# A change to a kernel

A Trainium2 kernel in raw Bass. Each change is traced through the code before it is run; then its result is given, and at the end why.

## The inputs

From the reference program:

~~~python
D_MODEL = 1024
BATCH = 1
SEQ = 512
DEPTH = 1
CTX_LEN = 256
GRID_W = 64
RET_HEADS = 8
RET_DK = 64
RET_DV = 64
QK_WIDTH = RET_HEADS * RET_DK
RET_WIDTH = RET_HEADS * RET_DV
RET_CHUNK = 128
ROPE_PAIRS_PER_AXIS = RET_DK // 4
ROPE_BASE = 10000.0
FNET_GROUPS = 4
FNET_GROUP_DIM = 128
FNET_WIDTH = FNET_GROUPS * FNET_GROUP_DIM
MIX_WIDTH = RET_WIDTH + FNET_WIDTH
Q_OFF = 0
K_OFF = Q_OFF + QK_WIDTH
V_OFF = K_OFF + QK_WIDTH
G_OFF = V_OFF + RET_WIDTH
F_OFF = G_OFF + RET_WIDTH
IN_WIDTH = F_OFF + FNET_WIDTH
PEER_HEADS = 8
PEER_D_KEY = 256
PEER_N_KEYS = 128
PEER_N_EXPERTS = PEER_N_KEYS * PEER_N_KEYS
PEER_TOPK = 16
PEER_BLOCK = 128
N_MOD = 6
EPS = 1e-6
kernel_name = 'hybrid_retention_fnet_peer_dit_layer'
_drawn_inputs = setup_inputs
def setup_inputs(seed: int = 0) -> dict:
    key = jax.random.key(seed)
    ks = jax.random.split(key, 24)
    f32 = jnp.float32
    def nrm(k, shape, scale):
        return jax.random.normal(k, shape, f32) * scale
    def gain(k, shape):
        return 1.0 + 0.05 * jax.random.normal(k, shape, f32)
    base_decay = -(5.0 + jnp.arange(RET_HEADS, dtype=f32)) * np.float32(np.log(2.0))
    return {
        'x': nrm(ks[0], (BATCH, SEQ, D_MODEL), 1.0),
        'c': nrm(ks[1], (BATCH, D_MODEL), 1.0),
        'ctx': nrm(ks[2], (BATCH, CTX_LEN, D_MODEL), 1.0),
        'c_ctx': nrm(ks[3], (D_MODEL,), 1.0),
        'w_ada': nrm(ks[4], (DEPTH, D_MODEL, N_MOD * D_MODEL), 0.5 * D_MODEL ** -0.5),
        'b_ada': nrm(ks[5], (DEPTH, N_MOD * D_MODEL), 0.01),
        'norm_pre_mix': gain(ks[6], (DEPTH, D_MODEL)),
        'norm_post_mix': gain(ks[7], (DEPTH, D_MODEL)),
        'w_in': nrm(ks[8], (DEPTH, D_MODEL, IN_WIDTH), D_MODEL ** -0.5),
        'ret_decay_fwd': base_decay[None, :] + nrm(ks[9], (DEPTH, RET_HEADS), 0.05),
        'ret_decay_bwd': base_decay[None, :] + nrm(ks[10], (DEPTH, RET_HEADS), 0.05),
        'ret_norm_gain': gain(ks[11], (DEPTH, RET_WIDTH)),
        'w_out': nrm(ks[12], (DEPTH, MIX_WIDTH, D_MODEL), MIX_WIDTH ** -0.5),
        'norm_pre_ffn': gain(ks[13], (DEPTH, D_MODEL)),
        'norm_post_ffn': gain(ks[14], (DEPTH, D_MODEL)),
        'peer_w_query': nrm(ks[15], (DEPTH, D_MODEL, PEER_HEADS * PEER_D_KEY), D_MODEL ** -0.5),
        'peer_sub_keys_1': nrm(ks[16], (DEPTH, PEER_N_KEYS, PEER_D_KEY // 2), (PEER_D_KEY // 2) ** -0.5),
        'peer_sub_keys_2': nrm(ks[17], (DEPTH, PEER_N_KEYS, PEER_D_KEY // 2), (PEER_D_KEY // 2) ** -0.5),
        'peer_u': nrm(ks[18], (DEPTH, PEER_N_EXPERTS, D_MODEL), D_MODEL ** -0.5),
        'peer_v': nrm(ks[19], (DEPTH, PEER_N_EXPERTS, D_MODEL), D_MODEL ** -0.5),
    }
def setup_inputs(seed=0):
    import zlib
    import numpy as np
    out = dict(_drawn_inputs(seed))
    spreads = {}
    factors = {'norm_post_ffn': 3.984}
    for name, (base, spread) in spreads.items():
        noise = np.random.default_rng([zlib.crc32(name.encode()), seed]).standard_normal(out[name].shape)
        drawn = base * np.exp(spread * noise) if base else spread * noise
        out[name] = jnp.asarray(drawn.astype(out[name].dtype))
    for name, factor in factors.items():
        out[name] = (out[name] * factor).astype(out[name].dtype)
    return out
~~~

## The kernel

This version passes the check below. Parts that the changes do not touch are left out, as marked.

~~~python
from contextlib import ExitStack
import math
import numpy as np
import concourse.bass as bass
from concourse import mybir
F32 = mybir.dt.float32
F32R = mybir.dt.float32r
U32 = mybir.dt.uint32
F16 = mybir.dt.float16
ALU = mybir.AluOpType
ACT = mybir.ActivationFunctionType
AX = mybir.AxisListType.X
P = 128
D = 1024
KC = D // P
N = 512
TB = N // P
NCTX = 256
CB = NCTX // P
GRID_W = 64
HEADS = 8
# ... lines 22 to 38 left out
KEEP = 2
# ... lines 40 to 100 left out
def gathers_at():
    used = [base + 5 * k // 4 for base, rows in zip((17, 31), SEARCH_ROWS[2:]) for k in range(sum(rows))]
    used += [PART_A - 6] * EARLY_ROWS + [b for b in range(PART_A, EB + V_ACT) for _ in range(act_rows(b))]
    first = []
# ... lines 105 to 124 left out
def build(nc, x, ctxt, cols, w_ada, w_in, w_out, w_q, keys, u_t, u_nat, v_nat, rope, fourier, ident_in,
          out, g_dram, w_dram, x2_dram):
    units = plan_units()
    n_units = len(units)
    es = ExitStack()
    with es:
        def sem(name):
            return es.enter_context(nc.semaphore(name))
        base = 16896
        K = 1024
# ... lines 135 to 143 left out
        rI = rB + 16 * K
        rS = rI + 16 * K
        small_at = [rS]
        def at(name, offset, shape, dt=F32):
            return nc.alloc_sbuf_tensor_at(name, [P] + shape, dt, offset=offset)
# ... lines 149 to 154 left out
        hT_hi = at("hT_hi", rA, [KC, N], F32R)
        hT_lo = at("hT_lo", rA + 16 * K, [KC, N], F32R)
# ... lines 157 to 161 left out
        xs = at("xs", rC, [TB, D])
# ... lines 163 to 176 left out
        xT = at("xT", rA + 16 * K, [KC, N])
        cxT = at("cxT", rB + 8 * K, [KC, NCTX])
# ... lines 179 to 197 left out
        cx = at("cx", rJ + 8 * K, [CB, D])
# ... lines 199 to 213 left out
        cT_hi = at("cT_hi", rB, [KC, NCTX], F32R)
        cT_lo = at("cT_lo", rB + 8 * K, [KC, NCTX], F32R)
# ... lines 216 to 240 left out
        x2_back = at("x2_back", rI, [TB, D])
# ... lines 242 to 244 left out
        ident = small("ident", [P])
# ... lines 246 to 252 left out
        mod_a = small("mod_a", [KC, 2])
        mod_b = small("mod_b", [2 * KC, 2])
        mod_t = small("mod_t", [2 * KC, 2])
        ss = small("ss", [16])
        rs = small("rs", [8])
# ... lines 258 to 260 left out
        ck_pos = small("ck_pos", [2, CB])
        ck_dec = small("ck_dec", [2, CB, HEADS])
# ... lines 263 to 274 left out
        ids = small("ids", [PICKS], U32)
        sp_w = small("sp_w", [PICKS])
        sp_act = small("sp_act", [PICKS])
# ... lines 278 to 283 stand in the diff
        y_banks = ps[:].rearrange("p (t h) n -> p t (h n)", h=2)
        wide = y_banks[:, TB - 1, :]
        eq = ps[:, 2:6, :].rearrange("p b n -> p (b n)").rearrange("p (h k a) -> p h k a", h=PH, k=TOPK)
        cols_in, ident_ld, x_in, cx_in = sem("cols_in"), sem("ident_ld"), sem("x_in"), sem("cx_in")
# ... lines 288 to 292 left out
        ada_used, split_hi, split_lo, split_used = (
            sem("ada_used"), sem("split_hi"), sem("split_lo"), sem("split_used"))
# ... lines 295 to 301 stand in the diff
        xn_done = sem("xn_done")
        tr_done, full_done, full_hi, full_lo = sem("tr_done"), sem("full_done"), sem("full_hi"), sem("full_lo")
# ... lines 304 to 343 left out
        def unit_src(n):
            kind, c0, j = units[n]
            src = dram_k[kind].rearrange("(c p) n -> p c n", p=P)
            if kind == "q":
                return src[:, :, c0:c0 + P]
            return src[:, 2 * j:2 * j + 2, c0:c0 + W512]
# ... lines 350 to 375 left out
        def _(sp):
            def load_unit(n):
                if n >= RAW:
# ... lines 379 to 389 stand in the diff
                    sp.dma_start(x2[:], x.rearrange("(b p) d -> p b d", p=P)).then_inc(x_again, 16)
                if n == RAW:
                    sp.dma_start(rope_sb[:], rope).then_inc(tail_in, 16)
                    sp.dma_start(keys_sb[:], keys).then_inc(tail_in, 16)
                load_unit(n)
            sp.wait_ge(xn_done, 10)
            sp.dma_start(x2_dram.rearrange("(b p) d -> p b d", p=P), x2[:]).then_inc(x2_out, 16)
            def load_u(b):
                if b >= U_RING:
                    sp.wait_ge(u_lo, b - U_RING + 1)
                sp.dma_start(blk_raw[b % U_RING][:], u_t[b:b + 1, :, :].rearrange("a p n -> p (a n)"),
                             ).then_inc(blk_in[b % U_RING], 16)
            def store_w(chunk, piece):
                e = EB // CHUNK_STEPS
                dst = w_dram[chunk:chunk + 1, :, :].rearrange("a p n -> p (a n)")
                sp.dma_start(dst[:, piece * (e * CHUNK):(piece + 1) * (e * CHUNK)],
                             w_stage[:, chunk % 2, piece * e:(piece + 1) * e, :].rearrange("p b t -> p (b t)"),
                             ).then_inc(w_stored[chunk % 2], 16)
            def load_v(b):
                if b >= U_RING:
                    sp.wait_ge(v_lo, b - U_RING + 1)
                else:
                    sp.wait_ge(u_lo, EB - U_RING + b + 1)
                sp.dma_start(blk_raw[b % U_RING][:], v_nat[b * P:(b + 1) * P, :]).then_inc(blk_in[b % U_RING], 16)
            sp.wait_ge(split_lo, n_units - 3)
            load_u(0)
            sp.wait_ge(split_lo, n_units - 2)
            load_u(1)
            sp.wait_ge(x2_out, 16)
# ... lines 419 to 421 left out
            for b in range(EB):
# ... lines 423 to 427 left out
                for _ in range(b >= PART_END or q is not None and q >= CHUNK_STEPS):
                    if stored < CHUNKS * CHUNK_STEPS:
                        if stored % CHUNK_STEPS == 0:
                            sp.wait_ge(w_evac, 2 * CHUNK_STEPS * (stored // CHUNK_STEPS + 1))
# ... lines 432 to 434 left out
            for half in range(2):
                sp.wait_ge(w_stored[half], 16 * CHUNK_STEPS * (CHUNKS // 2))
            for b in range(U_RING, EB):
                load_v(b)
            sp.dma_start(x2_back[:], x2_dram.rearrange("(b p) d -> p b d", p=P)).then_inc(x2_in, 16)
            for i, tb in enumerate(FIN_ORDER):
                for h in range(2):
                    part = slice(h * 512, h * 512 + 512)
                    sp.wait_ge(fin_done, 2 * i + h + 1)
                    sp.dma_start(out.rearrange("(b p) d -> p b d", p=P)[:, tb, part], fin[:, tb, part]).then_inc(out_done, 16)
            sp.wait_ge(out_done, 32 * TB)
        @block.gpsimd
        def _(pool):
# ... lines 448 to 453 left out
            pool.iota(ck_pos[:, 0, :], [[-P, CB]], base=NCTX - 1, channel_multiplier=-1,
                      allow_small_or_imprecise_dtypes=True).then_inc(iotas, 1)
            pool.iota(ck_pos[:, 1, :], [[P, CB]], base=0, channel_multiplier=1,
# ... lines 457 to 468 left out
            pool.memset(row_start[:, 0:1], 0.0).then_inc(iotas, 1)
            for i0, i1, at0, width in ((1, 4, 16, 8), (4, 8, 40, 4), (8, 16, 56, 1)):
# ... lines 471 to 477 stand in the diff
                g, kc = divmod(u, KC)
                pool.dma_start(part_w[u % PART_RING][:], w_ada[kc * P:(kc + 1) * P, (2 + g) * D:(3 + g) * D],
# ... lines 480 to 506 left out
        def _(act):
            act.dma_start(colp[:], cols).then_inc(cols_in, 16)
            act.dma_start(ident[:], ident_in).then_inc(ident_ld, 16)
# ... lines 510 to 513 left out
            act.wait_ge(silu_done, 1)
            act.activation(csil_r[:, :, 0:2], csil[:, :, 0:2], ACT.Copy).then_inc(silu_done, 1)
            def squares(srcs, first):
# ... lines 517 to 538 stand in the diff
                    act.wait_ge(ada_used, ADA_WHOLE + 1)
                act.activation(ada_hi[kc][:, cols], ada_w[kc][:, cols], ACT.Copy).then_inc(ada_r, 1)
            take_x(0)
# ... lines 542 to 555 left out
            def round_unit(n):
# ... lines 557 to 562 left out
                elif s in (18, 19):
                    act.wait_ge(*unit_used(s - 2))
                elif s >= SPLIT:
                    act.wait_ge(*unit_used(s - SPLIT))
                act.activation(ws_hi[slot(s)][:], raw[:, n % RAW, :], ACT.Copy).then_inc(split_hi, 1)
            def take_piece(p):
# ... lines 569 to 571 left out
                for tb in (2, 3, 0, 1) if p == 2 else range(TB):
                    src = ps[:, x_banks[p][tb], :]
                    dst = [k_sb[:, tb, :], v_sb[:, tb, :], (low if tb < 2 else up_hi)[:, tb % 2, :], q_sb[:, tb, :]][p]
                    act.activation(dst, src, ACT.Copy).then_inc(proj_taken, 1)
                for cb in range(CB if p < 2 else 0):
# ... lines 577 to 582 stand in the diff
                           ACT.Copy).then_inc(rows_out, 1)
            act.wait_ge(ada_done, 1)
            act.activation(mod_rows[0:4, D:3 * 512], ps[0:4, 2, :], ACT.Copy).then_inc(rows_out, 1)
            for p in range(n_proj):
                for j in range(4):
                    if p == n_proj - 1 and j == 2:
                        act.wait_ge(expo_done, HEADS)
                        act.activation(mask[:], mask[:], ACT.Exp).then_inc(mask_done, 1)
                        take_piece(p - 1)
                    if p or j:
                        round_unit(4 * p + j)
                    if p == 0:
                        for kc in range(2 * j, 2 * j + 2):
                            round_full(xT[:, kc, :], hT_hi[:, kc, :], 2 * kc)
                            round_full(cxT[:, kc, :], cT_hi[:, kc, :], 2 * kc + 1)
                if 0 < p < n_proj - 1:
                    take_piece(p - 1)
                if p == 0:
                    act.activation(lgt[:, 0, :], colp[:, C_DECP:C_END], ACT.Exp).then_inc(lg_act, 1)
                if p == 1:
# ... lines 603 to 605 left out
                    act.activation(tab_hi[:], tab_raw[:], ACT.Copy).then_inc(dft_r, 1)
# ... lines 607 to 619 left out
            def take_pair(m):
                act.wait_ge(qk_tr, m + 1)
                act.activation((kT if m < 4 else qT)[:, m % 4, :], ps[:, m % 4, :], ACT.Copy).then_inc(qk_taken, 1)
# ... lines 623 to 628 left out
            def round_y(g):
                for t in range(2):
# ... lines 631 to 633 left out
                    act.activation(y_hi[:, g % 2, t, 0:FT], ps[:, 2 * g + t, 0:FT], ACT.Copy).then_inc(y_r, 1)
            def round_four(g):
                act.wait_ge(dft2_done, g + 1)
                act.activation(four_hi[:, g, 0:HALF], ps[:, 2 * g, 0:HALF], ACT.Copy)
                act.activation(four_hi[:, g, HALF:N], ps[:, 2 * g, N - 1:HALF - 1:-1], ACT.Copy).then_inc(four_r, 1)
# ... lines 639 to 646 left out
            def square(c2):
# ... lines 648 to 650 left out
                act.activation(ret_sq[:, c2 % 2, :], ps[:, 2 * c2 + 1, :], ACT.Square).then_inc(rsq_done, 1)
            def root_ret(c2):
                act.wait_ge(rms_done, c2 + 1)
                act.activation(ret_rs[:, c2, :], ret_rs[:, c2, :], ACT.Sqrt).then_inc(rrt_done, 1)
            def round_ret(c2):
                act.wait_ge(mixr_done, c2 + 1)
                act.activation(ret_hi[:, c2, :], mix_r[:, c2, :], ACT.Copy).then_inc(ret_r, 1)
            def take_gain(i):
                act.wait_ge(gg_sum, i + 1)
                act.activation((gg_last if i // 2 else gg_mix)[:, i % 2 * 512:i % 2 * 512 + 512], ps[:, GAIN_BANKS[i], :],
                               ACT.Copy).then_inc(gg_step, 1)
# ... lines 662 to 683 left out
            def square_y(tb, h):
# ... lines 685 to 687 left out
                act.activation(junk2[:, 0, 0:512], ps[:, 2 * tb + h, :], ACT.Square,
                               accum_out=ss[:, 2 * tb + h:2 * tb + h + 1]).then_inc(ysq_done, 1)
            def root_y(tb):
                act.wait_ge(yms_done, tb + 1)
                act.activation(rs[:, tb:tb + 1], rs[:, tb:tb + 1], ACT.Sqrt, scale=1.0 / D).then_inc(yrt_done, 1)
            def square_x(tb):
                for h in range(2):
# ... lines 695 to 697 left out
                    act.activation(junk2[:, 1, 0:512], x2[:, tb, h * 512:h * 512 + 512], ACT.Square,
                                   accum_out=ss[:, 8 + 2 * tb + h:9 + 2 * tb + h]).then_inc(xsq_done, 1)
            def root_x(tb):
                act.wait_ge(xms_done, tb + 1)
                act.activation(rs[:, 4 + tb:5 + tb], rs[:, 4 + tb:5 + tb], ACT.Sqrt, scale=1.0 / D).then_inc(xrt_done, 1)
# ... lines 703 to 709 left out
                root_x(tb)
            take_gain(2)
            take_gain(3)
# ... lines 713 to 719 stand in the diff
                    last.then_inc(full_hi, 1)
                else:
                    act.wait_ge(full_done, full_count(m))
                    act.activation(hT_hi[:, m, :], full2[:, m, :], ACT.Copy).then_inc(full_hi, 1)
            def take_q(m):
# ... lines 725 to 727 left out
                act.activation(q_t[:, m % 2, :], ps[:, Q_BANKS[m % 2], :], ACT.Copy).then_inc(q_taken, 1)
# ... lines 729 to 733 left out
            def round_u(b, used, used_value):
                act.wait_ge(blk_in[b % U_RING], 16 * (b // U_RING + 1))
                act.wait_ge(used, used_value)
                act.activation(us_hi[u_slot(b)][:], blk_raw[b % U_RING][:], ACT.Copy).then_inc(u_hi, 1)
# ... lines 738 to 759 left out
            def take_w(q):
# ... lines 761 to 764 left out
                for r in range(2):
                    t0 = TOK_STEP * k + 4 * r
                    src = ps[:, 2 + r, :].rearrange("p (t b) -> p b t", t=4)
                    act.activation(w_stage[:, chunk % 2, :, t0:t0 + 4], src, ACT.Copy,
                                   scale=1.0 / W_SCALE).then_inc(w_evac, 1)
            def round_v(b):
# ... lines 771 to 779 left out
                act.activation(vs_hi[b % V_RING][:], blk_raw[b % U_RING][:], ACT.Copy).then_inc(v_hi, 1)
                act.wait_ge(coef_done, b + 1)
                act.activation(coef_hi[:, b % V_RING, :], coef[:, b % 2, :], ACT.Copy).then_inc(coef_r, 1)
# ... lines 783 to 819 left out
            for i, tb in enumerate(FIN_ORDER):
                for h in range(2):
# ... lines 822 to 826 left out
                    act.activation(fin_sq[:, 0:512], ps[:, 2 * tb + h, :], ACT.Square,
                                   accum_out=ss[:, 2 * tb + h:2 * tb + h + 1]).then_inc(ysq_done, 1)
                act.wait_ge(yms_done, TB + i + 1)
                act.activation(rs[:, tb:tb + 1], rs[:, tb:tb + 1], ACT.Sqrt, scale=1.0 / D).then_inc(yrt_done, 1)
        @block.vector
        def _(dve):
# ... lines 833 to 836 left out
            for tb in (2, 3):
                if tb == 3:
                    dve.wait_ge(ms_done, 1)
                dve.tensor_tensor_reduce(junk_x[:], xs[:, tb, :], xs[:, tb, :], 1.0, 0.0, ALU.mult, ALU.add,
                                         ss[:, tb:tb + 1]).then_inc(ms_done, 1)
            def scaled(i, t, first, count):
                dve.wait_ge(sq_done, 2 * i + 2)
                dve.wait_ge(ms_done, 2 + i)
                dve.tensor_scalar(ss[:, first:first + count], ss[:, first:first + count], 1.0 / D, EPS, ALU.mult,
                                  ALU.add).then_inc(ms_done, 1)
                dve.wait_ge(rt_done, i + 1)
                dve.reciprocal(rs[:, first:first + count], rs[:, first:first + count]).then_inc(rs_done, 1)
                dve.wait_ge(rs_done, i + 1)
                for tb in range(count):
# ... lines 851 to 857 stand in the diff
                ins.then_inc(lg_step, 1)
                dve.wait_ge(lg_step, steps[0])
            def modulation(bank, bada, gain):
                rows = ps[:, bank, 0:8 * KC].rearrange("p (c t) -> p c t", t=4)
                bias = colp[:, bada:bada + 2 * KC].unsqueeze(2).broadcast_to([P, 2 * KC, 2])
                dve.tensor_tensor(mod_t[:], rows[:, :, 0:2], bias, ALU.add).then_inc(mod_step, 1)
                dve.wait_ge(mod_step, 1)
                dve.tensor_tensor(mod_b[:], rows[:, :, 2:4], mod_t[:], ALU.add).then_inc(mod_step, 1)
                dve.wait_ge(mod_step, 2)
                dve.scalar_tensor_tensor(mod_a[:], mod_b[:, KC:2 * KC, :], 1.0,
# ... lines 868 to 892 stand in the diff
            def rest_unit(n):
# ... lines 894 to 911 stand in the diff
                    rest_of(lo[:, kc, :], t[:, kc, :], hi[:, kc, :], m)
            def add_parts(i):
                for u in part_group(i):
                    g, kc = divmod(u, KC)
                    dve.wait_ge(part_in[u % PART_RING], 16 * (u // PART_RING + 1))
                    if kc == 0:
                        dve.tensor_scalar(part_acc[g][:], part_w[u % PART_RING][:], csil[:, kc, 0:1], None,
                                          ALU.mult).then_inc(part_done, 1)
                    else:
                        dve.wait_ge(part_done, u)
                        dve.scalar_tensor_tensor(part_acc[g][:], part_w[u % PART_RING][:], csil[:, kc, 0:1],
                                                 part_acc[g][:], ALU.mult, ALU.add).then_inc(part_done, 1)
            for j in range(4):
                modulated(2 * j)
                modulated_rest(2 * j)
                modulated(2 * j + 1)
                modulated_rest(2 * j + 1)
                if j < 3:
                    rest_unit(j + 1)
            rsteps = [0]
            def rope(t, kind, tbs):
                for tb in tbs:
                    s = tb % 2
                    src = t[:, tb, :].rearrange("p (h a r) -> p h a r", h=HEADS, a=2)
                    one = rope_tmp[:, s, 0, :].rearrange("p (h a r) -> p h a r", h=HEADS, a=2)
# ... lines 937 to 941 left out
                    elif rsteps[0]:
                        dve.wait_ge(rope_step, rsteps[0])
                    for a in range(2):
                        dve.tensor_tensor(one[:, :, a, :], src[:, :, a, :], table(0), ALU.mult).then_inc(rope_step, 1)
                        dve.tensor_tensor(two[:, :, a, :], src[:, :, 1 - a, :], table(1 + a), ALU.mult).then_inc(rope_step, 1)
                    dve.wait_ge(rope_step, rsteps[0] + 4)
                    dve.tensor_tensor(t[:, tb, :], rope_tmp[:, s, 0, :], rope_tmp[:, s, 1, :], ALU.add).then_inc(rope_step, 1)
# ... lines 949 to 956 left out
            def weighted_context(d):
                for jb in range(CB):
# ... lines 959 to 985 left out
            for p in range(n_proj + 1):
                for j in range(4 if 0 < p < n_proj else 0):
# ... lines 988 to 998 left out
                    if p == 4 and j == 0:
                        dve.wait_ge(mod2_sum, 1)
                        dve.tensor_tensor(mod2[:].rearrange("p g c -> p (g c)"), ps[:, 4, 0:4 * KC],
                                          colp[:, C_BADA + 2 * KC:C_BADA + 6 * KC], ALU.add).then_inc(mod2_step, 1)
# ... lines 1003 to 1093 left out
            def mean_square(c2):
                dve.wait_ge(rsum_done, c2 + 1)
                dve.tensor_scalar(ret_rs[:, c2, :], ps[:, 6, :], 1.0 / DH, EPS, ALU.mult, ALU.add).then_inc(rms_done, 1)
# ... lines 1097 to 1161 left out
            def sum_y(tb):
                dve.wait_ge(ysq_done, 2 * tb + 2)
                dve.scalar_tensor_tensor(rs[:, tb:tb + 1], ss[:, 2 * tb:2 * tb + 1], D * EPS, ss[:, 2 * tb + 1:2 * tb + 2],
                                         ALU.add, ALU.add).then_inc(yms_done, 1)
            def sum_x(tb):
                dve.wait_ge(xsq_done, 2 * tb + 2)
                dve.scalar_tensor_tensor(rs[:, 4 + tb:5 + tb], ss[:, 8 + 2 * tb:9 + 2 * tb], D * EPS,
                                         ss[:, 9 + 2 * tb:10 + 2 * tb], ALU.add, ALU.add).then_inc(xms_done, 1)
                dve.wait_ge(xrt_done, tb + 1)
                dve.reciprocal(rs[:, 4 + tb:5 + tb], rs[:, 4 + tb:5 + tb]).then_inc(xrs_done, 1)
            def scaled_x(tb):
                dve.wait_ge(xrs_done, tb + 1)
                dve.tensor_scalar(xn2[:, tb, :], x2[:, tb, :], rs[:, 4 + tb:5 + tb], None, ALU.mult).then_inc(xn_done, 1)
            dve.wait_ge(x_again, 16)
            dve.wait_ge(gg_step, 2)
            for tb in range(TB):
# ... lines 1178 to 1183 left out
                dve.reciprocal(rs[:, tb:tb + 1], rs[:, tb:tb + 1]).then_inc(yrs_done, 1)
                dve.wait_ge(yrs_done, tb + 1)
                dve.wait_ge(y_scaled, 2 * tb + 2)
                for h in range(2):
                    part = slice(h * 512, h * 512 + 512)
                    dve.scalar_tensor_tensor(x2[:, tb, part], out_tmp[:, tb, part], rs[:, tb:tb + 1], x2[:, tb, part],
                                             ALU.mult, ALU.add).then_inc(x2_done, 1)
                if tb >= 2:
                    rest_unit(26 + tb)
                sum_x(tb)
# ... lines 1194 to 1200 stand in the diff
                    rest_unit(30)
                if m:
                    rest_of(hT_lo[:, m - 1, :], full2[:, m - 1, :], hT_hi[:, m - 1, :], 2 * KC + m - 1)
# ... lines 1204 to 1213 left out
            def round_of(count, op):
                step(dve.memset(guard[:], 0.0), False)
                for h in range(count):
                    step(op(h), h == count - 1)
            def top16(src, vals, idx, count, between):
                ops = (lambda h: dve.max(vals[h][:, 0:8], src[h]),
                       lambda h: dve.max_index(idx[h][:, 0:8], vals[h][:, 0:8], src[h]),
                       lambda h: dve.match_replace(src[h], vals[h][:, 0:8], src[h], NEG),
                       lambda h: dve.max(vals[h][:, 8:16], src[h]),
                       lambda h: dve.max_index(idx[h][:, 8:16], vals[h][:, 8:16], src[h]))
                for op in ops:
                    round_of(count, op)
# ... lines 1226 to 1236 left out
            for m in range(2 * PH):
                if m >= 3:
                    rest_unit(28 + m)
# ... lines 1240 to 1246 left out
            def search(tb, k, between):
                if tb not in TOP_ORDER[0:2]:
                    best_keys((tb,), (k,), [(h, a) for h in range(PH) for a in range(2)], between)
                first, second = tv[k][:, 0, :, :], tv[k][:, 1, :, :]
# ... lines 1251 to 1289 left out
            for i, tb in enumerate(TOP_ORDER):
                search(tb, i % 2, rows_between(SEARCH_ROWS[i]))
                if tb == TD:
                    dve.scalar_tensor_tensor(ids[:], picks[:, 0, tb, :], 128.0, picks[:, 1, tb, :], ALU.mult,
                                             ALU.add).then_inc(ids_done, 1)
# ... lines 1295 to 1297 left out
            dve.tensor_reduce(sm[:], picks[:, 2, :, :].rearrange("p b (h k) -> p (b h) k", h=PH), AX,
                              ALU.add).then_inc(soft_step, 1)
# ... lines 1300 to 1392 left out
            for i, tb in enumerate(FIN_ORDER):
# ... lines 1394 to 1400 left out
                dve.scalar_tensor_tensor(rs[:, tb:tb + 1], ss[:, 2 * tb:2 * tb + 1], D * EPS, ss[:, 2 * tb + 1:2 * tb + 2],
                                         ALU.add, ALU.add).then_inc(yms_done, 1)
                gained(1)
                dve.wait_ge(yrt_done, TB + i + 1)
                dve.reciprocal(rs[:, tb:tb + 1], rs[:, tb:tb + 1]).then_inc(yrs_done, 1)
                dve.wait_ge(yrs_done, TB + i + 1)
                dve.wait_ge(y_scaled, 2 * TB + 2 * i + 2)
                for h in range(2):
                    part = slice(h * 512, h * 512 + 512)
                    dve.scalar_tensor_tensor(fin[:, tb, part], fin[:, tb, part], rs[:, tb:tb + 1], x2_back[:, tb, part],
                                             ALU.mult, ALU.add).then_inc(fin_done, 1)
        @block.tensor
        def _(pe):
# ... lines 1414 to 1417 left out
            def keep_busy(count):
                for _ in range(count):
                    pe.matmul(ps[:, 7, :], ones[:], ones[:, 0:1].broadcast_to([P, 512]), start=True, stop=True)
# ... lines 1421 to 1426 left out
            def ada_split(kc):
                halves = ADA_HALVES if kc == KC - 1 else 1
                for half in range(halves):
# ... lines 1430 to 1437 left out
                                         start=False, stop=kc == KC - 1, skip_group_check=True)
                    if half < halves - 1:
# ... lines 1440 to 1454 stand in the diff
            ada_chunk(0)
            pe.wait_ge(ident_ld, 16)
# ... lines 1457 to 1468 left out
            pe.wait_ge(xt_taken, KC - 1)
            for ch in range(2 * KC):
                if ch % KC == 0:
# ... lines 1472 to 1479 stand in the diff
                return hi, lo
            def transpose_pair(m):
                if m >= 4:
                    pe.wait_ge(qk_taken, m - 3)
                for tb in range(TB):
                    src = (k_sb if m < 4 else q_sb)[:, tb, (m % 4) * P:(m % 4 + 1) * P]
                    last = pe.transpose(ps[:, m % 4, tb * P:(tb + 1) * P], src, ident[:])
                last.then_inc(qk_tr, 1)
            def sum_parts(first, last):
                if first == 0:
# ... lines 1490 to 1492 left out
                for u in range(first, last):
# ... lines 1494 to 1498 left out
            def states(d):
                pe.wait_ge(ckw_done, CB * (d + 1))
# ... lines 1501 to 1505 left out
                for c2 in range(PAIRS):
                    col = slice(c2 * P, (c2 + 1) * P)
                    for jb in range(CB):
                        pe.matmul(ps[:, 0, col], ck_w[d][:, jb, col], cv_sb[:, jb, col], start=jb == 0,
                                  stop=jb == CB - 1)
                for n in range(TB - 1):
                    for c2 in range(PAIRS):
                        col = slice(c2 * P, (c2 + 1) * P)
                        last = pe.matmul(ps[:, 1 + n, col], k_w[d][:, n, col],
                                         v_sb[:, n if d == 0 else TB - 1 - n, col], start=True, stop=True)
# ... lines 1516 to 1525 left out
            for p in range(n_proj):
                for j in range(4):
# ... lines 1528 to 1531 left out
                    hi, lo = unit_k(s)
                    rows_of = [(hT_hi, hT_lo, tb, x_banks[p][tb]) for tb in range(TB)]
                    rows_of += [(cT_hi, cT_lo, cb, c_banks[p][cb]) for cb in range(len(c_banks[p]))]
                    for kk in range(2 if p == 0 else 0):
                        kc = 2 * j + kk
# ... lines 1537 to 1542 stand in the diff
                    for r, (th, tl, tb, bank) in enumerate(rows_of if p else ()):
                        if j == 0 and bank_free[p][r]:
                            pe.wait_ge(proj_taken, bank_free[p][r])
# ... lines 1546 to 1552 left out
                        for kk in range(2):
                            kc = 2 * j + kk
                            if p == 4:
                                col = slice(tb * P, (tb + 1) * P)
                                last = split_mm(ps[:, bank, :], hi[:, kk, col], lo[:, kk, col], th[:, kc, :],
                                                tl[:, kc, :], kc == 0, kc == KC - 1)
                                continue
                            last = split_mm(ps[:, bank, :], th[:, kc, tb * P:(tb + 1) * P], tl[:, kc, tb * P:(tb + 1) * P],
                                            hi[:, kk, :], lo[:, kk, :], kc == 0, kc == KC - 1)
# ... lines 1562 to 1571 left out
            def dft1(g):
                col = slice(g * P, (g + 1) * P)
                for t in range(2):
                    bank = 2 * g + t
# ... lines 1576 to 1578 left out
                    if bank < 4:
                        pe.wait_ge(qk_taken, 5 + bank)
# ... lines 1581 to 1621 left out
            def outputs(c2):
                bank = ps[:, 2 * c2 + 1, :]
# ... lines 1624 to 1670 left out
            def out_part(s, tb, start, stop):
                half, j = OUT_UNITS[s - 20]
                hi, lo = unit_k(s)
# ... lines 1674 to 1726 left out
            def query_part(m, kc):
                s = 28 + m
                hi = ws_hi[slot(s)][:].rearrange("p (c n) -> p c n", c=KC)
                lo = ws_lo[slot(s)][:].rearrange("p (c n) -> p c n", c=KC)
# ... lines 1731 to 1759 left out
            def products(b, p, w, free):
# ... lines 1761 to 1763 left out
                hi = us_hi[w][:].rearrange("p (c n) -> p c n", c=KC)
                lo = us_lo[w][:].rearrange("p (c n) -> p c n", c=KC)
# ... lines 1766 to 1809 left out
            def mix_half(p, tb, half, start, stop):
                tok = slice(tb * P, (tb + 1) * P)
                col = slice(half * 512, half * 512 + 512)
# ... lines 1813 to 1864 left out
    return rope, np.ascontiguousarray(fourier.astype(f)), np.eye(P, dtype=f)
def layout(x, c, ctx, c_ctx, w_ada, b_ada, norm_pre_mix, norm_post_mix, w_in, ret_decay_fwd, ret_decay_bwd,
           ret_norm_gain, w_out, norm_pre_ffn, norm_post_ffn, peer_w_query, peer_sub_keys_1, peer_sub_keys_2,
           peer_u, peer_v):
    def col(a, n):
# ... lines 1870 to 1879 left out
    rope, fourier, ident = tables()
# ... lines 1881 to 1897 left out
~~~

## The check

Each version is built for the chip and then run in the instruction-level simulator with its race detector on. The run must end, and the outputs must be finite and agree with the reference within bounds. A version can fail by a data race, a semaphore race, a deadlock, NaN or inf, wrong values, a read of memory that it has not written, or a refusal by the build. The simulator fills memory that was never written with NaN and refuses most reads of bytes that still belong to an earlier tile.

## Change 1, to the kernel above

~~~diff
--- before.py
+++ after.py
@@ -278,6 +278,7 @@
         sp_coef = small("sp_coef", [PICKS])
         guard = small("guard", [1])
         junk = at("junk", rJ + 4 * K, [D])
+        junk_c = at("junk_c", rI + 8 * K, [D])
         full2 = at("full2", rI, [KC, N])
         junk2 = at("junk2", rB, [2, D])
         ps = es.enter_context(nc.psum_tensor("ps", [P, 8, 512], F32))
@@ -295,7 +296,7 @@
         iotas, silu_done, lg_step = sem("iotas"), sem("silu_done"), sem("lg_step")
         ada_done, rows_out, modc_done, part_done = sem("ada_done"), sem("rows_out"), sem("modc_done"), sem("part_done")
         mod2_sum, mod2_step, diag_done, gg_sum = sem("mod2_sum"), sem("mod2_step"), sem("diag_done"), sem("gg_sum")
-        xt_taken, ct_taken = sem("xt_taken"), sem("ct_taken")
+        xt_taken, ctr_done = sem("xt_taken"), sem("ctr_done")
         lg_act = sem("lg_act")
         mod_step = sem("mod_step")
         sq_done, ms_done, rt_done, rs_done = sem("sq_done"), sem("ms_done"), sem("rt_done"), sem("rs_done")
@@ -379,11 +380,13 @@
                     sp.wait_ge(split_lo, n - RAW + 1)
                 sp.dma_start(unit_dst(n), unit_src(n)).then_inc(raw_in[n % RAW], 16)
             sp.dma_start(xs[:], x.rearrange("(b p) d -> p b d", p=P)).then_inc(x_in, 16)
-            sp.dma_start(cx[:], ctxt.rearrange("(b p) d -> p b d", p=P)).then_inc(cx_in, 16)
             for kc in range(KC):
                 sp.dma_start(ada_w[kc][:], w_ada[kc * P:(kc + 1) * P, 0:2 * D]).then_inc(ada_in[kc], 16)
-            for n in range(n_units):
+            load_unit(0)
+            sp.dma_start(cx[:], ctxt.rearrange("(b p) d -> p b d", p=P)).then_inc(cx_in, 16)
+            for n in range(1, n_units):
                 if n == 8:
+                    sp.wait_ge(tr_done, KC)
                     sp.dma_start(tab_raw[:], fourier).then_inc(dft_in, 16)
                 if n == 20 + RAW:
                     sp.wait_ge(dft2_done, GROUPS)
@@ -471,7 +474,7 @@
                 pool.iota(row_start[:, i0:i1], [[width, i1 - i0]], base=at0, channel_multiplier=0,
                           allow_small_or_imprecise_dtypes=True).then_inc(iotas, 1)
             pool.iota(low_bits[:], [[0, 1]], base=15, channel_multiplier=0).then_inc(iotas, 1)
-            pool.wait_ge(tr_done, 2 * KC)
+            pool.wait_ge(ctr_done, KC)
             for u in range(parts):
                 if u >= PART_RING:
                     pool.wait_ge(part_done, u - PART_RING + 1)
@@ -517,22 +520,19 @@
                 for m, (src, bank) in enumerate(srcs):
                     if first + m:
                         act.wait_ge(sq_done, first + m)
-                    act.activation(junk[:], src, ACT.Square, accum_out=ss[:, bank:bank + 1]).then_inc(sq_done, 1)
+                    act.activation((junk_c if first else junk)[:], src, ACT.Square,
+                                   accum_out=ss[:, bank:bank + 1]).then_inc(sq_done, 1)
             act.activation(guard[:], csil[:, 0, 2:3], ACT.Sqrt)
             act.wait_ge(x_in, 16)
             squares([(xs[:, tb, :], tb) for tb in range(2)], 0)
             act.wait_ge(ms_done, 3)
             act.activation(rs[:, 0:TB], ss[:, 0:TB], ACT.Sqrt).then_inc(rt_done, 1)
-            act.wait_ge(cx_in, 16)
-            squares([(cx[:, tb, :], TB + tb) for tb in range(CB)], 2)
-            act.wait_ge(ms_done, 4)
-            act.activation(rs[:, TB:TB + CB], ss[:, TB:TB + CB], ACT.Sqrt).then_inc(rt_done, 1)
             def round_full(src, dst, m):
                 act.wait_ge(full_done, m + 1)
                 act.activation(dst, src, ACT.Copy).then_inc(full_hi, 1)
             def take_x(kc):
-                act.wait_ge(tr_done, 2 * kc + 1)
-                act.activation(xT[:, kc, :], ps[:, 4 + 2 * kc % 4, :], ACT.Copy).then_inc(xt_taken, 1)
+                act.wait_ge(tr_done, kc + 1)
+                act.activation(xT[:, kc, :], ps[:, 4 + kc % 4, :], ACT.Copy).then_inc(xt_taken, 1)
             def round_ada(kc, cols=slice(0, 2 * D)):
                 act.wait_ge(ada_in[kc], 16)
                 if kc == KC - 1:
@@ -577,6 +577,10 @@
                     src = ps[:, c_banks[p][cb], :]
                     act.activation([ck_sb, cv_sb][p][:, cb, :], src, ACT.Copy,
                                    scale=[DH ** -0.5, 1.0][p]).then_inc(proj_taken, 1)
+            act.wait_ge(cx_in, 16)
+            squares([(cx[:, tb, :], TB + tb) for tb in range(CB)], 2)
+            act.wait_ge(ms_done, 4)
+            act.activation(rs[:, TB:TB + CB], ss[:, TB:TB + CB], ACT.Sqrt).then_inc(rt_done, 1)
             round_unit(0)
             act.wait_ge(ada_used, KC)
             act.activation(mod_rows[0:4, 0:D], ps[0:4, 0:2, :].rearrange("p a n -> p (a n)"),
@@ -713,7 +717,7 @@
             round_unit(30)
             for m in range(KC):
                 if m in ACT_COLUMNS:
-                    act.wait_ge(tr_done, 2 * KC + m + 1)
+                    act.wait_ge(tr_done, KC + m + 1)
                     for dst in (full2[:, m, :], hT_hi[:, m, :]):
                         last = act.activation(dst, ps[:, X_BANKS[m], :], ACT.Identity, bias=mod2[:, 1, m:m + 1],
                                               scale=mod2_a[:, m:m + 1])
@@ -851,7 +855,6 @@
                     dve.tensor_scalar(t[:, tb, :], t[:, tb, :], rs[:, first + tb:first + tb + 1], None,
                                       ALU.mult).then_inc(xn_done, 1)
             scaled(0, xs, 0, TB)
-            scaled(1, cx, TB, CB)
             steps = [0]
             def lgs(ins):
                 steps[0] += 1
@@ -868,25 +871,14 @@
                                          colp[:, gain:gain + KC].unsqueeze(2).broadcast_to([P, KC, 2]),
                                          ALU.add, ALU.mult).then_inc(mod_step, 1)
                 dve.wait_ge(mod_step, 3)
-            def take_context(kc):
-                dve.wait_ge(tr_done, 2 * kc + 2)
-                dve.tensor_copy(cxT[:, kc, :], ps[:, 4 + (2 * kc + 1) % 4, 0:NCTX]).then_inc(ct_taken, 1)
             def rest_ada(kc, half=0, cols=slice(0, 2 * D)):
                 dve.wait_ge(ada_r, kc - ADA_WHOLE + 1 + half)
                 dve.tensor_tensor(ada_lo[kc][:, cols], ada_w[kc][:, cols], ada_hi[kc][:, cols].bitcast(F32),
                                   ALU.subtract).then_inc(ada_l, 1)
-            for kc in range(4):
-                take_context(kc)
-            rest_ada(2)
-            rest_ada(3)
-            take_context(4)
-            take_context(5)
-            for kc in range(4, KC - 1):
+            for kc in range(2, KC - 1):
                 rest_ada(kc)
             for half in range(ADA_HALVES):
                 rest_ada(KC - 1, half, slice(half * D, half * D + D))
-            take_context(6)
-            take_context(7)
             dve.wait_ge(ada_done, 1)
             dve.wait_ge(rows_out, 1)
             dve.tensor_copy(mod_rows[0:4, 3 * 512:2 * D], ps[0:4, 3, :]).then_inc(rows_out, 1)
@@ -894,18 +886,22 @@
                 dve.wait_ge(split_hi, n + 1)
                 dve.tensor_tensor(ws_lo[slot(n)][:], raw[:, n % RAW, :], ws_hi[slot(n)][:].bitcast(F32),
                                   ALU.subtract).then_inc(split_lo, 1)
+            scaled(1, cx, TB, CB)
             rest_unit(0)
             dve.wait_ge(modc_done, 1)
             modulation(4, C_BADA, C_NPM)
             def rest_of(dst, src, hi, m):
                 dve.wait_ge(full_hi, m + 1)
                 dve.tensor_tensor(dst, src, hi.bitcast(F32), ALU.subtract).then_inc(full_lo, 1)
+            def context_bank(kc):
+                return ps[:, 6 + kc // 2 % 2, kc % 2 * NCTX:kc % 2 * NCTX + NCTX]
             def modulated(kc):
-                for m, t in ((2 * kc, xT), (2 * kc + 1, cxT)):
-                    if kc == 0:
+                for m, src, t in ((2 * kc, xT[:, kc, :], xT), (2 * kc + 1, context_bank(kc), cxT)):
+                    if m == 0:
                         dve.wait_ge(xt_taken, KC)
-                        dve.wait_ge(ct_taken, KC)
-                    dve.tensor_scalar(t[:, kc, :], t[:, kc, :], mod_a[:, kc, m % 2:m % 2 + 1],
+                    if m % 2:
+                        dve.wait_ge(ctr_done, kc // 2 * 2 + 2)
+                    dve.tensor_scalar(t[:, kc, :], src, mod_a[:, kc, m % 2:m % 2 + 1],
                                       mod_b[:, kc, m % 2:m % 2 + 1], ALU.mult, ALU.add).then_inc(full_done, 1)
             def modulated_rest(kc):
                 for m, t, hi, lo in ((2 * kc, xT, hT_hi, hT_lo), (2 * kc + 1, cxT, cT_hi, cT_lo)):
@@ -1194,7 +1190,7 @@
             scaled_x(TB - 1)
             for m in range(KC + 1):
                 if m < KC and m not in ACT_COLUMNS:
-                    dve.wait_ge(tr_done, 2 * KC + m + 1)
+                    dve.wait_ge(tr_done, KC + m + 1)
                     dve.tensor_scalar(full2[:, m, :], ps[:, X_BANKS[m], :], mod2_a[:, m:m + 1], mod2[:, 1, m:m + 1],
                                       ALU.mult, ALU.add).then_inc(full_done, 1)
                 if m == 3:
@@ -1440,15 +1436,22 @@
                         last.then_inc(ada_used, 1)
                 last.then_inc(ada_used if kc < KC - 1 else ada_done, 1)
             def transposed(kc):
-                for m in (2 * kc, 2 * kc + 1):
-                    if m < 2:
-                        pe.wait_ge(xn_done, (TB, TB + CB)[m])
-                    if m >= 4:
-                        pe.wait_ge(ct_taken if m % 2 else xt_taken, kc - 1)
-                    for tb in range(CB if m % 2 else TB):
-                        src = (cx if m % 2 else xs)[:, tb, kc * P:(kc + 1) * P]
-                        last = pe.transpose(ps[:, 4 + m % 4, tb * P:(tb + 1) * P], src, ident[:])
-                    last.then_inc(tr_done, 1)
+                if kc == 0:
+                    pe.wait_ge(xn_done, TB)
+                if kc >= 4:
+                    pe.wait_ge(xt_taken, kc - 3)
+                for tb in range(TB):
+                    last = pe.transpose(ps[:, 4 + kc % 4, tb * P:(tb + 1) * P], xs[:, tb, kc * P:(kc + 1) * P], ident[:])
+                last.then_inc(tr_done, 1)
+            def context_transposed(kc):
+                if kc == 0:
+                    pe.wait_ge(xn_done, TB + CB)
+                if kc >= 4:
+                    pe.wait_ge(full_done, 4 * (kc // 2 - 1))
+                for cb in range(CB):
+                    col = kc % 2 * NCTX + cb * P
+                    last = pe.transpose(ps[:, 6 + kc // 2 % 2, col:col + P], cx[:, cb, kc * P:(kc + 1) * P], ident[:])
+                last.then_inc(ctr_done, 1)
             pe.wait_ge(iotas, 2)
             keep_busy(WARM)
             pe.wait_ge(silu_done, 1)
@@ -1472,8 +1475,8 @@
                     pe.wait_ge(rows_out, 1 if ch == 0 else 3)
                 last = pe.transpose(ps[:, 4, 4 * ch:4 * ch + 4], mod_rows[0:4, ch * P:(ch + 1) * P], ident[0:4, 0:4])
             last.then_inc(modc_done, 1)
-            pe.wait_ge(ct_taken, KC)
-            keep_busy(KEEP)
+            for kc in range(4):
+                context_transposed(kc)
             def unit_k(s):
                 hi = ws_hi[slot(s)][:].rearrange("p (c n) -> p c n", c=2)
                 lo = ws_lo[slot(s)][:].rearrange("p (c n) -> p c n", c=2)
@@ -1537,6 +1540,9 @@
                         for r, (th, tl, tb, bank) in enumerate(rows_of):
                             if r in (0, TB):
                                 pe.wait_ge(full_lo, 2 * kc + 1 + r // TB)
+                            if r == TB and kc in (1, 3):
+                                context_transposed(kc + 3)
+                                context_transposed(kc + 4)
                             last = split_mm(ps[:, bank, :], th[:, kc, tb * P:(tb + 1) * P],
                                             tl[:, kc, tb * P:(tb + 1) * P], hi[:, kk, :], lo[:, kk, :], kc == 0,
                                             kc == KC - 1)
~~~

### Trace

1. Hunks in order, without judgement.
- New `junk_c` at rI+8K, [D] F32 (4 KiB).
- Semaphore `ct_taken` goes, `ctr_done` comes.
- SP: `cx` load moves after `load_unit(0)`; a `tr_done, KC` wait comes before the `tab_raw` load.
- Pool: the part ring waits `ctr_done, KC` in place of `tr_done, 2 * KC`.
- ACT: `squares` picks `junk_c` for the context. The context squares, the `ms_done, 4` wait and the Sqrt of `rs[:, TB:TB + CB]` leave the early code. `take_x` uses `tr_done >= kc+1` and bank 4+kc%4.
- ACT: the removed context block reappears just before `round_unit(0)`.
- ACT second norm: `tr_done, KC + m + 1`.
- DVE: the early `scaled(1, cx, TB, CB)` is removed; `take_context` is removed; `scaled(1, ...)` reappears just before `rest_unit(0)`.
- DVE: `modulated` reads context from banks 6 and 7 after `ctr_done`.
- DVE second norm: `KC + m + 1`.
- PE: `transposed` does x only; new `context_transposed`; four calls after `modc_done`, where the `ct_taken` wait and `keep_busy(KEEP)` went; four more inside p = 0.

2. Are the new `tr_done` numbers consistent? `transposed(kc)` increments once, so kc = 0, 3, 7 give 1, 4, 8. `take_x(0)`, `take_x(3)`, `take_x(7)` wait 1, 4, 8 and read banks 4, 7, 7. The second norm formerly counted from 16 and now from 8: `KC + m + 1` gives 9 for m = 0 and 16 for m = 7. The counts agree.

3. Is a bank of x overwritten too early? `transposed(4)` writes bank 4 after `xt_taken >= 1`, which `take_x(0)` gives; `transposed(7)` writes bank 7 after `xt_taken >= 4`. `pe.wait_ge(xt_taken, kc - 3)` closes this.

4. Do the context transposes respect their banks? kc = 0, 1 fill bank 6 columns 0..255 and 256..511; kc = 2, 3 fill bank 7. DVE waits `ctr_done >= 2` for kc 0 and 1, `>= 4` for 2 and 3, so both halves are complete before DVE reads. kc = 4 waits `full_done >= 4*(2-1) = 4`, covering m = 0..3, hence both reads of bank 6. kc = 6 waits 8, covering m = 0..7 and bank 7. The last pair reads need `ctr_done >= 8`. Transposes do not accumulate here, so two halves sharing a bank lose nothing. The first use of banks 6 and 7 follows `pe.wait_ge(xt_taken, KC - 1)`; bank 7 last held kc = 7, which needs xt_taken 8. Between them stands the wait for `rows_out >= 3`. ACT's first `rows_out` increment comes in program order after all `take_x` calls if those stand in lines 542 to 555, which are left out. ScalarE is strict FIFO per the Trainium skill's PSUM page, so ACT has finished that copy when its later increment lands. Whether `x_banks[0]` or `c_banks[0]` include 6 or 7 is in left-out lines.

5. Where do the moved context statistics stand on the two engines? The two sides are written out in program order.
ACT, from the printed code:
 a. `act.wait_ge(cx_in, 16)`
 b. `squares([(cx...)], 2)`: waits sq_done 2, then 3; leaves it at 4.
 c. `act.wait_ge(ms_done, 4)`
 d. Sqrt, `rt_done` to 2.
 e. `round_unit(0)`
 f. `act.wait_ge(ada_used, KC)`
 g. copy of `mod_rows[0:4, 0:D]`, `.then_inc(rows_out, 1)`.
DVE, after the `rest_ada` calls:
 h. `dve.wait_ge(ada_done, 1)`
 i. `dve.wait_ge(rows_out, 1)`
 j. `tensor_copy` of `mod_rows[0:4, 3 * 512:2 * D]`, rows_out +1.
 k. `scaled(1, cx, TB, CB)`: waits sq_done 4 and ms_done 3, then the `tensor_scalar` increments ms_done.

6. Who can bring `ms_done` to 4 before k? The two `tensor_tensor_reduce` for tb = 2 and 3 give 1 and 2; `scaled(0, ...)` waits 2 and gives 3. The fourth increment is in `scaled(1, ...)`, which is k. The wait values 3 in `scaled(1)` and 4 in ACT match that count exactly. So c waits for k.

7. Who can bring `rows_out` to 1 before i? The printed increments are ACT's g, ACT's second copy (`mod_rows[0:4, D:3 * 512]`) and DVE's j. PE waits for 1 and later for 3, which equals those three in total. Both ACT increments follow c on the same queue, and j follows i. So i waits for g.

8. The cycle: ACT at c needs DVE's k, k stands behind i, i needs ACT's g, and g stands behind c. Does anything unlock it? In the old DVE order `scaled(1, cx, TB, CB)` directly followed `scaled(0, ...)`, ahead of the `rows_out` wait, so the `ms_done` chain was independent of `rows_out`. The new text places it after `def rest_unit`, whose body runs only when called. The hunks leave no hidden line between the `rows_out` wait and `scaled(1, ...)`. Nothing breaks the cycle, on any schedule.

9. Does the program get as far as that? `ada_done` at h comes from `ada_split(7)` on PE, fed by `ada_r` and `ada_l`; neither uses the context now. `cx_in` arrives: SP issues the load after `load_unit(0)`, which waits on no ring slot. If something stalled sooner, it would still be a hang. PE stops at `rows_out, 1` for ch = 0, SP at a `split_lo` wait and Pool at `ctr_done, KC`.

10. Remaining places, briefly. `cx` is read by PE until kc = 7; the part ring waits for all eight by `pool.wait_ge(ctr_done, KC)`. The `tab_raw` load has only the x wait, and its address is left out. `junk_c` spans rI+8K to rI+12K, inside the 16 KiB of rI; which early tile shares those bytes is in left-out lines. These are possible races only, with no printed line that shows one.

11. Weighing: the bank and count rewrites hold. The moved block forms a two-engine cycle through `ms_done >= 4` and `rows_out >= 1`, certain on every schedule and met before the first projection. The overlap of `junk_c` stays unproven and ranks below. The forecast is a run that stops with ACT and DVE waiting on each other.

Verdict before the run: it deadlocks (chance of passing: 3 in 100).

### Result

The version deadlocked.

~~~text
DeadlockException: Deadlock detected!
simulate(): machine quiescent with 42 timeline(s) still parked — deadlock:
  core 0 I-2183: parked on SemWait { wait: SyncWait { sync_type: semaphore, id: 145, ant_name: Some("ms_done"), wait_mode: sem_ge_imm, wait_value: Some(4), wait_reg: None }, receive_overhead_ns: 8 }
  core 0 I-249: parked on SemWait { wait: SyncWait { sync_type: semaphore, id: 127, ant_name: Some("split_lo"), wait_mode: sem_ge_imm, wait_value: Some(1), wait_reg: None }, receive_overhead_ns: 0 }
  core 0 I-4537: parked on SemWait { wait: SyncWait { sync_type: semaphore, id: 133, ant_name: Some("rows_out"), wait_mode: sem_ge_imm, wait_value: Some(1), wait_reg: None }, receive_overhead_ns: 7 }
  core 0 I-8116: parked on SemWait { wait: SyncWait { sync_type: semaphore, id: 133, ant_name: Some("rows_out"), wait_mode: sem_ge_imm, wait_value: Some(1), wait_reg: None }, receive_overhead_ns: 29 }
[cut]
~~~

## Trying a fix

Step 8's cycle: I-2183 is ScalarE at `ms_done` 4; one I-4537/I-8116 `rows_out` 1 wait is VectorE's, the other TensorE's. I-249's `split_lo` 1 follows; the list is cut. The context block must follow ScalarE's row copies, keeping VectorE's late `scaled(1, cx, TB, CB)`.

~~~diff
--- before.py
+++ after.py
@@ -578,8 +578,4 @@
                     act.activation([ck_sb, cv_sb][p][:, cb, :], src, ACT.Copy,
                                    scale=[DH ** -0.5, 1.0][p]).then_inc(proj_taken, 1)
-            act.wait_ge(cx_in, 16)
-            squares([(cx[:, tb, :], TB + tb) for tb in range(CB)], 2)
-            act.wait_ge(ms_done, 4)
-            act.activation(rs[:, TB:TB + CB], ss[:, TB:TB + CB], ACT.Sqrt).then_inc(rt_done, 1)
             round_unit(0)
             act.wait_ge(ada_used, KC)
@@ -588,4 +584,8 @@
             act.wait_ge(ada_done, 1)
             act.activation(mod_rows[0:4, D:3 * 512], ps[0:4, 2, :], ACT.Copy).then_inc(rows_out, 1)
+            act.wait_ge(cx_in, 16)
+            squares([(cx[:, tb, :], TB + tb) for tb in range(CB)], 2)
+            act.wait_ge(ms_done, 4)
+            act.activation(rs[:, TB:TB + CB], ss[:, TB:TB + CB], ACT.Sqrt).then_inc(rt_done, 1)
             for p in range(n_proj):
                 for j in range(4):
~~~

ScalarE now raises `rows_out` before waiting for `ms_done` 4, so VectorE reaches `scaled(1, cx, TB, CB)`; the counts of `sq_done`, `ms_done` and `rt_done` stay. `junk_c` is now written after `ada_done`, which helps if its bytes held an ada tile, but would damage `mod_rows` if that tile lies there. Its address is left out. Bank use by hidden lines is a further risk. Passing is more likely than not. Chance of passing: 72 in 100.

The patched version passed the check.

The pass confirms that the moved block breaks the cycle and that the hidden bank lines and `junk_c` hold in this order; it was not run on a chip. The patch cures the fault. "The context block must follow" is too strong: only the `ms_done` wait has to stand behind the first `rows_out` copy. The squares lose their place ahead of the `ada_used` and `ada_done` waits. Moving `scaled(1, cx, TB, CB)` directly ahead of `dve.wait_ge(rows_out, 1)`, behind the `rest_ada` calls, would also break the cycle; that was not run.

## Why change 1 failed

The deciding rule comes from the code: each engine runs its stream in order, and each of the two waits needs an increment queued behind the other. In the kernel before the change, `scaled(1, cx, TB, CB)` directly followed `scaled(0, xs, 0, TB)`, ahead of the `rows_out` wait. A chip would hang too, since the Trainium skill's page on debugging hangs names unsatisfiable semaphore waits as a cause; not run there.

The trace in hindsight. The forecast was right, and steps 5 to 8 decided it. The parked `split_lo` wait fits step 9's place for SP; no printed line of the message shows Pool's. Step 4 rested on left-out lines for the `take_x` calls and the bank lists. Its "Transposes do not accumulate" agrees with the Trainium skill's PSUM page, which calls four transposes packed into one bank fine because nothing accumulates. The deadlock left step 10's doubts about `junk_c` and `tab_raw` open. The patched version keeps both lines and passed with the race detector on, so neither is a fault there. Because it writes `junk_c` later, that pass does not prove the earlier place of the squares.

To carry over. When a chain of cross-engine handshakes is moved on in-order engines, write the streams out around the new place. Check that no wait needs an increment that stands behind another engine's wait whose own increment stands behind the first wait.
